# A change to a kernel

A Trainium2 kernel in raw Bass for eight cores. Each change is traced through the code before it is run; then its result is given, and at the end why.

## The inputs

From the reference program:

~~~python
D_MODEL = 1024
BATCH = 8
SEQ = 4096
DEPTH = 1
HEAD_DIM = 64
DIL_GROUPS = ((128, 1), (512, 4), (2048, 16))
DIL_HEADS = 4
DIL_WIDTH = len(DIL_GROUPS) * DIL_HEADS * HEAD_DIM
DIL_OUT = DIL_HEADS * HEAD_DIM
SWA_Q_HEADS = 16
SWA_KV_HEADS = 2
SWA_REP = SWA_Q_HEADS // SWA_KV_HEADS
SWA_WINDOW = 128
SWA_Q_WIDTH = SWA_Q_HEADS * HEAD_DIM
SWA_KV_WIDTH = SWA_KV_HEADS * HEAD_DIM
N_ALIBI_HEADS = SWA_Q_HEADS + len(DIL_GROUPS) * DIL_HEADS
ATTN_BLOCK = 128
SPLIT_SIZES = (DIL_WIDTH, DIL_WIDTH, DIL_WIDTH, SWA_Q_WIDTH, SWA_KV_WIDTH, SWA_KV_WIDTH, D_MODEL, D_MODEL)
SPLIT_POINTS = tuple(sum(SPLIT_SIZES[:i + 1]) for i in range(len(SPLIT_SIZES) - 1))
IN_COLS = sum(SPLIT_SIZES)
N_EXPERTS = 32
TOP_K = 4
D_FF = 1024
SWIGLU_LIMIT = 7.0
SWIGLU_ALPHA = 1.702
MOE_BLOCK = 128
LN_EPS = 1e-5
DEEPNORM_ALPHA = (2 * DEPTH) ** 0.25
DEEPNORM_BETA = (8 * DEPTH) ** -0.25
NEG_INF = -1e30
def setup_inputs(seed: int = 0) -> dict:
    key = jax.random.key(seed)
    ks = jax.random.split(key, 20)
    f32 = jnp.float32
    beta = DEEPNORM_BETA
    col_scale = jnp.concatenate([
        jnp.ones((2 * DIL_WIDTH,), f32), jnp.full((DIL_WIDTH,), beta, f32),
        jnp.ones((SWA_Q_WIDTH + SWA_KV_WIDTH,), f32), jnp.full((SWA_KV_WIDTH,), beta, f32),
        jnp.ones((2 * D_MODEL,), f32)])
    nrm = lambda k, shape: jax.random.normal(k, shape, f32)
    return {
        "x": nrm(ks[0], (BATCH, SEQ, D_MODEL)),
        "w_in": nrm(ks[1], (DEPTH, D_MODEL, IN_COLS)) * (D_MODEL ** -0.5) * col_scale,
        "sinks": 0.5 * nrm(ks[2], (DEPTH, SWA_Q_HEADS)),
        "w_proj_a": nrm(ks[3], (DEPTH, DIL_OUT, D_MODEL)) * (DIL_OUT ** -0.5),
        "w_proj_b": nrm(ks[4], (DEPTH, SWA_Q_WIDTH, D_MODEL)) * (SWA_Q_WIDTH ** -0.5),
        "w_out": nrm(ks[5], (DEPTH, D_MODEL, D_MODEL)) * (D_MODEL ** -0.5) * beta,
        "ln1_g": 1.0 + 0.05 * nrm(ks[6], (DEPTH, D_MODEL)),
        "ln1_b": 0.02 * nrm(ks[7], (DEPTH, D_MODEL)),
        "router_w": nrm(ks[8], (DEPTH, D_MODEL, N_EXPERTS)) * (D_MODEL ** -0.5),
        "router_b": 0.01 * nrm(ks[9], (DEPTH, N_EXPERTS)),
        "w_gate": nrm(ks[10], (DEPTH, N_EXPERTS, D_MODEL, D_FF)) * (D_MODEL ** -0.5),
        "b_gate": 0.02 * nrm(ks[11], (DEPTH, N_EXPERTS, D_FF)),
        "w_up": nrm(ks[12], (DEPTH, N_EXPERTS, D_MODEL, D_FF)) * (D_MODEL ** -0.5),
        "b_up": 0.02 * nrm(ks[13], (DEPTH, N_EXPERTS, D_FF)),
        "w_down": nrm(ks[14], (DEPTH, N_EXPERTS, D_FF, D_MODEL)) * (D_FF ** -0.5) * beta,
        "b_down": 0.02 * nrm(ks[15], (DEPTH, N_EXPERTS, D_MODEL)),
        "ln2_g": 1.0 + 0.05 * nrm(ks[16], (DEPTH, D_MODEL)),
        "ln2_b": 0.02 * nrm(ks[17], (DEPTH, D_MODEL)),
    }
~~~

## The kernel

This version passes the check below. Parts that the changes do not touch are left out, as marked.

~~~python
import numpy as np
from contextlib import ExitStack
import concourse.bass as bass
import concourse.mybir as mybir
from concourse.bass_utils import run_bass_kernel_spmd
F32 = mybir.dt.float32
BF16 = mybir.dt.bfloat16
I32 = mybir.dt.int32
U32 = mybir.dt.uint32
AF = mybir.ActivationFunctionType
ALU = mybir.AluOpType
AX = mybir.AxisListType
S = 4096
D = 1024
NT = S // 128
NCORES = 8
ALPHA = 2.0 ** 0.25
LN_EPS = 1e-5
NEG = -1.0e30
NE = 32
CAP = 640
NB = CAP // 128
SG = CAP // 2
NSLOT = NE * CAP
IN_COLS = 5632
C_AQ, C_AK, C_AV, C_BQ, C_BK, C_BV, C_GA, C_GB = 0, 768, 1536, 2304, 3328, 3456, 3584, 4608
SLOPES = [2.0 ** (-8.0 * (h + 1) / 28.0) for h in range(28)]
MASKS = [(127, 1), (128, 1), (128, 4), (128, 16)]
DIL = [1, 1, 4, 16]
def host_consts():
    ident = np.eye(128, dtype=np.float32)
    nd = np.zeros((128, 4, 256), dtype=np.float32)
    k = np.arange(128)[:, None]
    q = np.arange(256)[None, :]
    for m, (maxd, scale) in enumerate(MASKS):
        diff = q - k
        nd[:, m, :] = np.where((diff >= 0) & (diff <= maxd), -8.0 * scale * diff, NEG)
    return ident, nd.reshape(128, 4 * 256)
JOBS = []
for _i in range(6):
    JOBS += [(0, _i), (1 + _i % 3, _i // 3)]
JOBS += [(0, 6), (0, 7)]
NJ = len(JOBS)
# ... lines 44 to 68 stand in the diff
    nd = sum(16 for j in range(u // 16) if JOBS[j][0] > 0) + (u % 16 + 1 if JOBS[u // 16][0] > 0 else 0)
    return nd, u + 1 - nd
class Own:
    def __init__(self, sem):
        self.sem, self.n = sem, 0
    def mark(self, inst):
        inst.then_inc(self.sem, 1)
        self.n += 1
def build():
    nc = bass.Bass("TRN2", target_bir_lowering=False)
    x = nc.dram_tensor("x", [S, D], F32, kind="ExternalInput").ap()
    w_in = nc.dram_tensor("w_in", [D, IN_COLS], F32, kind="ExternalInput").ap()
    ident_d = nc.dram_tensor("ident", [128, 128], F32, kind="ExternalInput").ap()
    negd_d = nc.dram_tensor("negd", [128, 1024], F32, kind="ExternalInput").ap()
    sinkc_d = nc.dram_tensor("sinkc", [128, 16], F32, kind="ExternalInput").ap()
    out = nc.dram_tensor("out", [S, D], F32, kind="ExternalOutput").ap()
    o_d = nc.dram_tensor("o_scratch", [S, 1280], BF16, kind="ExternalOutput").ap()
    nd_d = nc.dram_tensor("nd_scratch", [S, 780], F32, kind="ExternalOutput").ap()
    w_in_v = w_in.rearrange("(dc p) c -> p dc c", p=128)
    wpa_d = nc.dram_tensor("w_proj_a", [256, D], F32, kind="ExternalInput").ap()
    wpb_d = nc.dram_tensor("w_proj_b", [D, D], F32, kind="ExternalInput").ap()
    wo_d = nc.dram_tensor("w_out", [D, D], F32, kind="ExternalInput").ap()
    lnp_d = nc.dram_tensor("lnp", [128, 4 * D], F32, kind="ExternalInput").ap()
    rw_d = nc.dram_tensor("router_w", [D, 32], F32, kind="ExternalInput").ap()
    rb_d = nc.dram_tensor("rb", [128, 32], F32, kind="ExternalInput").ap()
    cst_d = nc.dram_tensor("cst", [128, 320], F32, kind="ExternalInput").ap()
    wgate_d = nc.dram_tensor("w_gate", [32, D, D], F32, kind="ExternalInput").ap()
    wup_d = nc.dram_tensor("w_up", [32, D, D], F32, kind="ExternalInput").ap()
    wdown_d = nc.dram_tensor("w_down", [32, D, D], F32, kind="ExternalInput").ap()
    bgu_d = nc.dram_tensor("bgu", [128, 512], F32, kind="ExternalInput").ap()
    bdn_d = nc.dram_tensor("b_down", [32, D], F32, kind="ExternalInput").ap()
    y32_d = nc.dram_tensor("y32_scratch", [S, D], F32, kind="ExternalOutput").ap()
    xs_d = nc.dram_tensor("xs_scratch", [NSLOT, D], BF16, kind="ExternalOutput").ap()
    ys_d = nc.dram_tensor("ys_scratch", [NSLOT + 128, D], BF16, kind="ExternalOutput").ap()
    gs_d = nc.dram_tensor("gs_scratch", [NSLOT, 1], F32, kind="ExternalOutput").ap()
    gT_d = nc.dram_tensor("gT_scratch", [32, S], F32, kind="ExternalOutput").ap()
    es = ExitStack()
    with es:
        def sb(name, shape, dt, st=es):
            return st.enter_context(nc.sbuf_tensor("sb_" + name, shape, dt))
        def ps(name, shape, dt, st=es):
            return st.enter_context(nc.psum_tensor("ps_" + name, shape, dt))
        def sem(name):
            return es.enter_context(nc.semaphore(name))
        s_bar = sem("barrier")
        def barrier(e, k):
            e.drain().then_inc(s_bar, 1)
            e.wait_ge(s_bar, 5 * k)
        ident = sb("ident", [128, 128], F32)
        identb = sb("identb", [128, 128], BF16)
        esink = sb("esink", [128, 8, 2], F32)
        idx_all = sb("idx_all", [128, NT * 4], I32)
        gate_all = sb("gate_all", [128, NT * 4], F32)
        cst = sb("cst", [128, 320], F32)
        utri, ones_f, iota_e, ebase = cst[:, 0:128], cst[:, 128:256], cst[:, 256:288], cst[:, 288:320]
        W0 = sb("W0", [128, 8192], BF16)
        OT0 = sb("OT0", [128, 5120], BF16)
        XM = sb("XM", [128, 36864], BF16)
        xm = XM[:].rearrange("p (c t) -> p c t", c=8)
        xT, mT = xm[:, :, 512:S + 512], xm[:, :, 0:S]
        v_own = Own(sem("v_own"))
        a_own = Own(sem("a_own"))
        p_own = Own(sem("p_own"))
        NU = 16 * NJ
        with ExitStack() as p1:
            negd = sb("negd", [128, 4, 256], F32, p1)
            QT = [sb("QT%d" % i, [128, S + 128], BF16, p1) for i in range(2)]
            KT = [sb("KT0", [128, S], BF16, p1), OT0]
            V = [sb("V%d" % i, [128, NT, 2, 65], BF16, p1) for i in range(2)]
            wq = [sb("wq%d" % i, [128, 8, 128], BF16, p1) for i in range(2)]
            wk = [sb("wk%d" % i, [128, 8, 128], BF16, p1) for i in range(2)]
            wv = [sb("wv%d" % i, [128, 8, 128], BF16, p1) for i in range(2)]
            bias = [sb("bias%d" % i, [128, 2, 512], F32, p1) for i in range(2)]
            tmp = [sb("tmp%d" % i, [128, 2, 512], F32, p1) for i in range(2)]
            PT = [sb("PT%d" % i, [128, 2, 512], BF16, p1) for i in range(4)]
            ob = [sb("ob%d" % i, [128, 4, 2, 64], BF16, p1) for i in range(2)]
            raw = [sb("raw%d" % i, [128, 2, 2, 65], F32, p1) for i in range(3)]
            den = [sb("den%d" % i, [128, 2, 2], F32, p1) for i in range(2)]
# ... lines 147 to 158 stand in the diff
        d_wk = [sem("d_wk%d" % i) for i in range(2)]
        d_wv = [sem("d_wv%d" % i) for i in range(2)]
        d_ob = [sem("d_ob%d" % i) for i in range(2)]
        d_raw = [sem("d_raw%d" % i) for i in range(3)]
        d_nd = [sem("d_nd%d" % i) for i in range(2)]
        d_oc = [sem("d_oc%d" % i) for i in range(2)]
        s1_set, s1_esink, s1_bias = sem("s1_set"), sem("s1_esink"), sem("s1_bias")
        s0_tr, s0_ea, s0_ev = sem("s0_tr"), sem("s0_ea"), sem("s0_ev")
        s1_pj, s1_pja, s1_pjv = sem("s1_pj"), sem("s1_pja"), sem("s1_pjv")
        s1_sc, s1_add, s1_exp, s1_pv = sem("s1_sc"), sem("s1_add"), sem("s1_exp"), sem("s1_pv")
        s1_oa, s1_ov = sem("s1_oa"), sem("s1_ov")
        def width(g):
            return 384 if g == 3 else 512
        def sp_1(e):
            e.dma_start(out=ident[:], in_=ident_d).then_inc(d_ident, 16)
            e.dma_start(out=negd[:].rearrange("p m c -> p (m c)"), in_=negd_d).then_inc(d_negd, 16)
            e.dma_start(out=esink[:].rearrange("p a h -> p (a h)"), in_=sinkc_d).then_inc(d_sink, 16)
            for u in range(NU):
                j, t = u // 16, u % 16
                g, p = JOBS[j]
                nd, ns = outs(u)
                if g == 0 and t % 2 == 1:
                    i = ns // 2 - 1
                    e.wait_ge(s1_ov, ns)
                    e.dma_start(out=o_d[(t - 1) * 256:(t + 1) * 256, p * 128:(p + 1) * 128].rearrange("(n q) c -> q n c", q=128),
                                in_=ob[i % 2][:].rearrange("q n h c -> q n (h c)")).then_inc(d_ob[i % 2], 16)
                    if j == NJ - 1 and t == 7:
                        e.wait_ge(d_ob[0], 16 * 29)
                        e.wait_ge(d_oc[0], 16 * 5)
                        e.wait_ge(s1_sc, 16 * 12)
                        attn_in(e, 0)
                elif g > 0:
                    i = nd - 1
                    r = DIL[g]
                    nbs = NT // r
                    t0 = 2 * t // nbs + r * 128 * (2 * t % nbs)
                    rows = nd_d[t0:t0 + 255 * r + 1:r, (p * 3 + g - 1) * 130:(p * 3 + g) * 130]
                    e.wait_ge(s1_oa, nd)
                    e.dma_start(out=rows.rearrange("(n q) c -> q n c", q=128),
                                in_=raw[i % 3][:].rearrange("q n h c -> q n (h c)")).then_inc(d_raw[i % 3], 16)
            for i in range(2):
                e.wait_ge(d_ob[i], 16 * 32)
            for i in range(3):
# ... lines 202 to 214 stand in the diff
                        e.dma_start(out=wq[j % 2][:, :, h * 64:(h + 1) * 64], in_=w_in_v[:, :, c0:c0 + 64]).then_inc(d_wq[j % 2], 16)
                else:
# ... lines 217 to 225 stand in the diff
                g, p = JOBS[j]
                if j >= 2:
                    e.wait_ge(s1_add, 16 * (j - 1))
                for h in range(2):
                    for kb in range(2):
                        m = e.tensor_scalar(out=bias[j % 2][:, h, kb * 256:(kb + 1) * 256], in0=negd[:, g, :],
                                            scalar1=float(slopes_of(g, p)[h]), scalar2=None, op0=ALU.mult)
                m.then_inc(s1_bias, 1)
            def sums_in(i):
                pp, t = i // 8, i % 8
                if i == 0:
                    e.wait_ge(s0_tr, NT)
                if i % 8 == 0:
                    for k in range(3):
                        e.wait_ge(d_raw[k], 16 * 16 * (pp + 1))
                if i >= 2:
                    e.wait_ge(p_own.sem, combined[i - 2])
                e.dma_start(out=nd[i % 2][:].rearrange("q n g h c -> q n (g h c)"),
                            in_=nd_d[t * 512:(t + 1) * 512, pp * 390:(pp + 1) * 390].rearrange("(n q) c -> q n c", q=128)).then_inc(d_nd[i % 2], 16)
            def combine(i):
                pp, t = i // 8, i % 8
                b = nd[i % 2]
                e.wait_ge(d_nd[i % 2], 16 * (i // 2 + 1))
                p_own.mark(e.tensor_tensor(out=b[:, :, 0, :, :], in0=b[:, :, 0, :, :], in1=b[:, :, 1, :, :], op=ALU.add))
                e.wait_ge(p_own.sem, p_own.n)
                p_own.mark(e.tensor_tensor(out=b[:, :, 0, :, :], in0=b[:, :, 0, :, :], in1=b[:, :, 2, :, :], op=ALU.add))
                e.wait_ge(p_own.sem, p_own.n)
                if i >= 2:
                    e.wait_ge(d_oc[i % 2], 16 * (i // 2))
                p_own.mark(e.tensor_tensor(out=b[:, :, 0, :, 64], in0=b[:, :, 0, :, 64], in1=minus[:], op=ALU.pow))
                e.wait_ge(p_own.sem, p_own.n)
                p_own.mark(e.tensor_tensor(out=oc[i % 2][:], in0=b[:, :, 0, :, 0:64],
                                           in1=b[:, :, 0, :, 64:65].to_broadcast([128, 4, 2, 64]), op=ALU.mult))
                combined.append(p_own.n)
                e.wait_ge(p_own.sem, p_own.n)
                e.dma_start(out=o_d[t * 512:(t + 1) * 512, 1024 + pp * 128:1152 + pp * 128].rearrange("(n q) c -> q n c", q=128),
                            in_=oc[i % 2][:].rearrange("q n h c -> q n (h c)")).then_inc(d_oc[i % 2], 16)
            combined = []
            p_own.mark(e.memset(minus[:], -1.0))
            x_in(0)
            e.dma_start(out=wk[1][:], in_=w_in_v[:, :, C_BK:C_BK + 128]).then_inc(d_wk[1], 16)
            e.dma_start(out=wv[1][:], in_=w_in_v[:, :, C_BV:C_BV + 128]).then_inc(d_wv[1], 16)
            weights_in(0)
            x_in(1)
            for i in range(2):
                e.memset(V[i][:, :, :, 64:65], 1.0)
                m = e.memset(QT[i][:, S:S + 128], 0.0)
            m.then_inc(s1_set, 1)
# ... lines 274 to 282 stand in the diff
                for i in {8: (0, 1), 9: (2, 3), 10: (4, 5), 11: (6, 7)}.get(j, ()):
                    sums_in(i)
                    if i >= 1:
                        combine(i - 1)
                if j == 11:
                    combine(7)
            sums_in(8)
            for i in range(8, 16):
                if i + 1 < 16:
                    sums_in(i + 1)
                if i == 14:
                    first_weights(e)
                combine(i)
            for i in range(2):
# ... lines 297 to 309 stand in the diff
                kind, j, tg = GROUPS[n]
                if n >= 2:
                    if by_act(n - 2):
                        e.wait_ge(s1_pja, TAKEN[n - 2][0])
                    else:
                        e.wait_ge(s1_pjv, TAKEN[n - 2][1])
                d = 1 if j < 0 else j // 2 % 2
                nth = 1 if j < 0 else 1 + (j // 2) // 2 + (d == 1)
                if tg == 0:
                    if kind == "Q":
                        e.wait_ge(d_wq[j % 2], 16 * sum(2 if JOBS[x][0] == 0 else 1 for x in range(j % 2, j + 1, 2)))
                    elif kind in "kK":
                        e.wait_ge(d_wk[d], 16 * nth)
                    else:
                        e.wait_ge(d_wv[d], 16 * nth)
                if kind in "kQK":
                    w = wq[j % 2] if kind == "Q" else wk[d]
                    for dc in range(8):
                        m = e.matmul(out=pj[n % 2][:], lhsT=w[:, dc, :], rhs=xT[:, dc, tg * 512:(tg + 1) * 512],
                                     start=(dc == 0), stop=(dc == 7))
                else:
                    r = 1 if j < 0 else DIL[JOBS[j][0]]
                    nbs = NT // r
                    for k4 in range(4):
                        qb = tg * 4 + k4
                        t0 = qb // nbs + r * 128 * (qb % nbs)
                        for dc in range(8):
                            m = e.matmul(out=pj[n % 2][:, k4 * 128:(k4 + 1) * 128],
                                         lhsT=xT[:, dc, t0:t0 + 127 * r + 1:r], rhs=wv[d][:, dc, :],
                                         start=(dc == 0), stop=(dc == 7))
                m.then_inc(s1_pj, 1)
            def scores(u):
                j, t = u // 16, u % 16
                g = JOBS[j][0]
                Kb, Qb = KT[int(g > 0)], QT[j % 2]
                for kb in range(2):
                    kblk = 2 * t + kb
# ... lines 347 to 353 stand in the diff
                j, t = u // 16, u % 16
                g = JOBS[j][0]
                nbs = NT // DIL[g]
                Vb = V[int(g > 0)]
                e.wait_ge(s1_exp, u + 1)
                if u >= 2:
                    nd, ns = outs(u - 2)
                    if JOBS[(u - 2) // 16][0] > 0:
                        e.wait_ge(s1_oa, nd)
                    else:
                        e.wait_ge(s1_ov, ns)
                for q in range(2):
                    qb = 2 * t + q
                    for h in range(2):
                        if qb % nbs > 0:
                            P = PT[u % 4] if q == 1 else PT[(u - 1) % 4]
                            c0 = (1 - q) * 256 + 128
                            e.matmul(out=pO[u % 2][:, q, h, :], lhsT=P[:, h, c0:c0 + 128], rhs=Vb[:, qb - 1, h, :],
                                     start=True, stop=False)
# ... lines 373 to 400 stand in the diff
            kind, j, tg = GROUPS[n]
            r = 1 if j < 0 else DIL[JOBS[j][0]]
            d = int(j >= 0 and JOBS[j][0] > 0)
            if kind in "vV":
                return (V[d][:, tg * 4:(tg + 1) * 4, :, 0:64],
                        pj[n % 2][:].rearrange("p (k h c) -> p k h c", k=4, h=2))
            dst = QT[j % 2] if kind == "Q" else KT[d]
            if r == 1:
                return dst[:, tg * 512:(tg + 1) * 512], pj[n % 2][:]
            w = 512 // r
            return (dst[:, 0:S].rearrange("p (r m) -> p r m", r=r)[:, :, tg * w:(tg + 1) * w],
                    pj[n % 2][:].rearrange("p (m r) -> p r m", r=r))
        def act_1(e):
            def take(n):
                e.wait_ge(s1_pj, n + 1)
                dst, src = place_of(n)
                e.copy(out=dst, in_=src).then_inc(s1_pja, 1)
            def turned(tg):
# ... lines 419 to 425 stand in the diff
                if nd > 3:
                    e.wait_ge(d_raw[(nd - 1) % 3], 16 * ((nd - 1) // 3))
# ... lines 428 to 441 stand in the diff
                    if u >= 4:
                        e.wait_ge(s1_pv, u - 2)
                    e.activation(out=PT[u % 4][:, :, 0:w], in_=tmp[u % 2][:, :, 0:w], func=AF.Exp, scale=0.125).then_inc(s1_exp, 1)
                    for n in groups_at(u):
                        if by_act(n):
# ... lines 447 to 452 stand in the diff
                dst, src = place_of(n)
                e.tensor_copy(out=dst, in_=src).then_inc(s1_pjv, 1)
            def turned(tg):
# ... lines 456 to 462 stand in the diff
                i = (ns - 1) // 2
                b = u % 2
                e.wait_ge(s1_pv, u + 1)
                v_own.mark(e.tensor_tensor(out=den[b][:], in0=pO[b][:, :, :, 64],
                                           in1=esink[:, p, :].unsqueeze(1).to_broadcast([128, 2, 2]), op=ALU.add))
                e.wait_ge(v_own.sem, v_own.n)
                v_own.mark(e.reciprocal(out=den[b][:], in_=den[b][:]))
                e.wait_ge(v_own.sem, v_own.n)
                if i >= 2 and t % 2 == 0:
                    e.wait_ge(d_ob[i % 2], 16 * (i // 2))
                e.tensor_tensor(out=ob[i % 2][:, t % 2 * 2:t % 2 * 2 + 2, :, :], in0=pO[b][:, :, :, 0:64],
# ... lines 474 to 488 stand in the diff
                    if u % 16 == 0:
                        e.wait_ge(s1_bias, j + 1)
# ... lines 491 to 503 stand in the diff
        def quarter(q, kind):
            n = 3 * q + kind
            w, m = (0, n) if n < 3 else (1 + (n - 3) // 4, (n - 3) % 4)
            return W[w][:, m * 2048:(m + 1) * 2048].rearrange("p (c f) -> p c f", c=8)
        wga, wgb, wpb = [[quarter(q, kind) for q in range(4)] for kind in range(3)]
        wpa = W0[:, 6144:8192].rearrange("p (c f) -> p c f", c=2)
        wo = W[4][:].rearrange("p (c f) -> p c f", c=8)
        oT = [OT0[:].rearrange("p (c t) -> p c t", c=10), W[3][:, 2048:7168].rearrange("p (c t) -> p c t", c=10)]
        NYB = 3
        with ExitStack() as p2:
            rw = sb("rw", [128, 8, 32], F32, p2)
            rb = sb("rb", [128, 32], F32, p2)
            ln1 = sb("ln1", [128, 2, 1024], F32, p2)
            sa = sb("sa", [128, 512], F32, p2)
            sb_ = sb("sb", [128, 512], F32, p2)
            xz = [sb("xz%d" % i, [128, D], F32, p2) for i in range(4)]
            ybf = [W[3][:, 7168:8192]] + [sb("ybf%d" % i, [128, D], BF16, p2)[:] for i in range(1, NYB)]
            yT = sb("yT", [128, 8, 128], F32, p2)
            stats = sb("stats", [128, 12], F32, p2)
            mv = [sb("mv%d" % i, [128, 4], F32, p2) for i in range(2)]
            nhalf = sb("nhalf", [128, 1], F32, p2)
            lg = sb("lg", [128, 32], F32, p2)
            top8 = sb("top8", [128, 8], F32, p2)
            idx8 = sb("idx8", [128, 8], U32, p2)
            idxf = [sb("idxf%d" % i, [128, 4], F32, p2) for i in range(2)]
            mask = sb("mask", [128, 32], F32, p2)
            slotf = sb("slotf", [128, 32], F32, p2)
            ovf = sb("ovf", [128, 32], F32, p2)
            lim = sb("lim", [128, 32], F32, p2)
            CNT = sb("CNT", [128, 32], F32, p2)
            oh = sb("oh", [128, 4, 4, 32], F32, p2)
            j4 = sb("j4", [128, 4, 32], F32, p2)
            gd = sb("gd", [128, 4, 32], F32, p2)
            gts = oh[0:32, :, :, :].rearrange("p t k x -> p (t k x)")
            slotk = sb("slotk", [128, 4, 4], F32, p2)
            okk = sb("okk", [128, 4, 4], F32, p2)
            e16 = sb("e16", [128, 4, 4], F32, p2)
            s4 = sb("s4", [128, 4], F32, p2)
            GA, GB, PA, PB, Z0, Z1, TB, CL = [ps("B%d" % i, [128, 512], F32, p2) for i in range(8)]
        d_c2, d_wpa, d_wo2 = sem("d_c2"), sem("d_wpa"), sem("d_wo2")
        d_w2 = [sem("d_w2_%d" % i) for i in range(4)]
        d_oT = [sem("d_oT%d" % i) for i in range(2)]
        d_x2 = [sem("d_x2_%d" % i) for i in range(4)]
        d_y32 = [sem("d_y32_%d" % i) for i in range(4)]
        d_xs2 = [sem("d_xs2_%d" % i) for i in range(NYB)]
        d_gs2, d_gts = sem("d_gs2"), sem("d_gts")
        s2_ga, s2_gb, s2_pa, s2_pb, s2_o, s2_rt, s2_lg, s2_ps, s2_gt = (sem("s2_" + n) for n in (
            "ga", "gb", "pa", "pb", "o", "rt", "lg", "ps", "gt"))
        s2_sa, s2_sb, s2_yTe, s2_yb, s2_e, s2_gts = (sem("s2_" + n) for n in ("sa", "sb", "yTe", "yb", "e", "gts"))
        s2_ma, s2_mb, s2_z, s2_var, s2_y, s2_mask, s2_dif, s2_clr, s2_idx, s2_gate, s2_gd = (sem("s2_" + n) for n in (
            "ma", "mb", "z", "var", "y", "mask", "dif", "clr", "idx", "gate", "gd"))
        s2_add, s2_rs = sem("s2_add"), sem("s2_rs")
        Y_AT, LOGITS_AT, CAST_AT, POS_AT, PLACE_AT = 10, 12, 12, 13, 14
        EXP_AT, GATE_AT, GT_AT = 19, 20, 21
        NSLOTS = NSL + 15
        SENT = 2 * (NSL - GT_AT + 1)
        def tile_at(s, first):
            t = s - first
            return t // 2 if t >= 0 and t % 2 == 0 and t // 2 < NT else None
        def group_at(s, first):
            k = s - first
            return k // 8 if k >= 0 and k % 8 == 0 and k // 8 < 8 else None
        def quarter_in(e, q):
            e.dma_start(out=wga[q], in_=w_in_v[:, :, C_GA + q * 256:C_GA + (q + 1) * 256]).then_inc(d_w2[q], 16)
            e.dma_start(out=wgb[q], in_=w_in_v[:, :, C_GB + q * 256:C_GB + (q + 1) * 256]).then_inc(d_w2[q], 16)
            for h in range(2):
                e.dma_start(out=wpb[q][h * 64:(h + 1) * 64, :, :],
                            in_=wpb_d[h * 512:(h + 1) * 512, q * 256:(q + 1) * 256].rearrange("(c p) d -> p c d", p=64)).then_inc(d_w2[q], 16)
        def first_weights(e):
            e.dma_start(out=wpa, in_=wpa_d.rearrange("(c p) d -> p c d", p=128)).then_inc(d_wpa, 16)
            quarter_in(e, 0)
        def pool_2w(e):
            for q in range(1, 4):
                quarter_in(e, q)
            for hf in range(2):
                hs = slice(hf * 512, (hf + 1) * 512)
                e.dma_start(out=wo[:, :, hs], in_=wo_d.rearrange("(c p) d -> p c d", p=128)[:, :, hs]).then_inc(d_wo2, 16)
        def sp_2w(e):
            e.dma_start(out=cst[:], in_=cst_d).then_inc(d_c2, 16)
            e.dma_start(out=rw[:], in_=rw_d.rearrange("(dc p) e -> p dc e", p=128)).then_inc(d_c2, 16)
# ... lines 584 to 615 left out
        def pe_2(e):
            def front(s):
# ... lines 618 to 622 left out
                for bank, done, free, w_ in ((GA, s2_ga, s2_sa, wga[q]), (GB, s2_gb, s2_sb, wgb[q])):
                    if s >= 1:
                        e.wait_ge(free, s)
                    for dc in range(8):
                        m = e.matmul(out=bank[:], lhsT=w_[:, dc, qs], rhs=xT[:, dc, ts],
# ... lines 628 to 700 left out
        def act_2(e):
            for s in range(NSLOTS):
                k = group_at(s, GT_AT)
                if k is not None:
# ... lines 705 to 707 left out
                    e.copy(out=gts, in_=TB[0:32, :]).then_inc(s2_gts, 1)
# ... lines 709 to 715 left out
                if 0 <= t < 2 * NT:
# ... lines 717 to 720 left out
                    e.copy(out=yT[:, hf * 4:(hf + 1) * 4, :], in_=TB[:].rearrange("p (c t) -> p c t", c=4)).then_inc(s2_yTe, 1)
                T = tile_at(s, CAST_AT)
                if T is not None:
                    if T >= NYB:
                        e.wait_ge(d_xs2[T % NYB], 64 * (T // NYB))
                    e.copy(out=ybf[T % NYB], in_=xz[T % 4][:]).then_inc(s2_yb, 1)
# ... lines 727 to 730 left out
        def dve_2(e):
# ... lines 732 to 777 left out
            def residual(t):
                T, hf = t // 2, t % 2
                hs = slice(hf * 512, (hf + 1) * 512)
# ... lines 781 to 783 left out
                e.scalar_tensor_tensor(out=xz[T % 4][:, hs], in0=xz[T % 4][:, hs], scalar=float(ALPHA), in1=(Z0, Z1)[hf][:],
# ... lines 785 to 832 left out
        def pool_2(e):
# ... lines 834 to 839 left out
            for s in range(NSLOTS):
# ... lines 841 to 857 left out
                elif s > GT_AT:
# ... lines 859 to 861 left out
                if s in (NSL - 6, NSL - 4, NSL - 2, NSL):
# ... lines 863 to 865 left out
                    elif s == NSL - 4:
                        load(e, 0, wup, wup_d, d_wu, 0)
                    elif s == NSL - 2:
# ... lines 869 to 878 left out
        with ExitStack() as p4:
# ... lines 880 to 887 left out
            pT = [ps("pT%d" % i, [128, 1024], BF16, p4) for i in range(2)]
            pG = [ps("pG%d" % i, [128, 512], F32, p4) for i in range(2)]
            pU = [ps("pU%d" % i, [128, 512], F32, p4) for i in range(2)]
            pY = [ps("pY%d" % i, [128, 512], F32, p4) for i in range(2)]
# ... lines 892 to 952 left out
        def pe_3(e):
            def turn(e_, blk):
                n = e_ * NTB + blk
                if blk == 0:
                    e.wait_ge(d_xs[e_ % 2], 16 * (e_ // 2 + 1))
                if n >= 2:
                    e.wait_ge(s3_Te, n - 1)
                for dc in range(8):
                    m = e.transpose(out=pT[n % 2][:, dc * 128:(dc + 1) * 128],
                                    in_=xs[e_ % 2][:, blk, dc * 128:(dc + 1) * 128], identity=identb[:])
                m.then_inc(s3_T, 1)
            for blk in range(NTB):
                turn(0, blk)
            for e_ in range(NE):
# ... lines 967 to 970 left out
                for n in range(16):
# ... lines 972 to 987 left out
                    if n in TURN_AT and e_ + 1 < NE:
                        turn(e_ + 1, TURN_AT.index(n))
# ... lines 990 to 1000 left out
        def act_3(e):
            def turned(e_, blk):
                n = e_ * NTB + blk
                e.wait_ge(s3_T, n + 1)
                if e_ >= 2 and blk == 0:
                    e.wait_ge(s3_U, (e_ - 1) * 16)
                e.copy(out=xsT[e_ % 2][:, :, blk * 128:(blk + 1) * 128],
                       in_=pT[n % 2][:].rearrange("p (c t) -> p c t", c=8)).then_inc(s3_Te, 1)
            for blk in range(NTB):
                turned(0, blk)
            for e_ in range(NE):
                for n in range(16):
# ... lines 1013 to 1017 left out
                    if n in TURN_AT and e_ + 1 < NE:
                        turned(e_ + 1, TURN_AT.index(n))
# ... lines 1020 to 1074 left out
        with ExitStack() as p5:
# ... lines 1076 to 1082 left out
            pZ = [ps("pZ%d" % i, [128, 1024], F32, p5) for i in range(2)]
# ... lines 1084 to 1245 left out
~~~

## The check

Each version is built for the chip and then run in the instruction-level simulator with its race detector on. The run must end, and the outputs must be finite and agree with the reference within bounds. A version can fail by a data race, a semaphore race, a deadlock, NaN or inf, wrong values, a read of memory that it has not written, or a refusal by the build. The simulator fills memory that was never written with NaN and refuses most reads of bytes that still belong to an earlier tile.

## Change 1, to the kernel above

~~~diff
--- before.py
+++ after.py
@@ -44,25 +44,38 @@
 def slopes_of(g, p):
     return (SLOPES[p], SLOPES[8 + p]) if g == 0 else tuple(SLOPES[16 + (g - 1) * 4 + 2 * p + h] for h in range(2))
 GROUPS = []
-for _t in range(8):
-    GROUPS += [("k", -1, _t), ("v", -1, _t), ("Q", 0, _t)]
-FIRST = {0: 0}
-for _j in range(1, NJ):
+for _t in range(9):
+    if _t < 8:
+        GROUPS += [("k", -1, _t), ("v", -1, _t), ("Q", 0, _t)]
+    if _t > 0:
+        GROUPS += [("Q", 1, _t - 1), ("K", 1, _t - 1), ("V", 1, _t - 1)]
+FIRST = {}
+for _j in range(2, NJ):
     FIRST[_j] = len(GROUPS)
     GROUPS += [("Q", _j, _t) for _t in range(8)]
     if JOBS[_j][0] > 0:
         GROUPS += [("K", _j, _t) for _t in range(8)] + [("V", _j, _t) for _t in range(8)]
 FIRST[NJ] = len(GROUPS)
+PAST = {}
+for _n, (_kind, _j, _t) in enumerate(GROUPS):
+    PAST[_kind, _j] = _n + 1
 def by_act(n):
-    return n % 2 == 0 if n < 24 else JOBS[GROUPS[n][1]][0] > 0
+    kind, j, t = GROUPS[n]
+    return n % 2 == 0 if j < 1 else JOBS[j][0] > 0
 TAKEN = []
 for _n in range(len(GROUPS)):
     _a, _v = TAKEN[-1] if TAKEN else (0, 0)
     TAKEN.append((_a + by_act(_n), _v + (not by_act(_n))))
+def early(tg):
+    n0 = 0 if tg == 0 else 6 * tg - 3
+    return range(n0, n0 + 3)
 def groups_at(u):
     j, t = u // 16, u % 16
     if j + 1 >= NJ:
         return range(0)
+    if j == 0:
+        n0 = early(t // 2 + 1)[-1] + 1 if t < 14 else early(7)[-1] + 4
+        return range(n0, n0 + 1) if t % 2 == 0 else range(n0 + 1, n0 + 3)
     n0, n1 = FIRST[j + 1], FIRST[j + 2]
     return range(n0 + (n1 - n0) * t // 16, n0 + (n1 - n0) * (t + 1) // 16)
 def outs(u):
@@ -147,12 +160,15 @@
             minus = sb("minus", [128, 4, 2], F32, p1)
             with ExitStack() as p0:
                 xb = [sb("xb%d" % i, [128, 4, D], BF16, p0) for i in range(2)]
-                pst = [ps("pst%d" % i, [128, 1024], BF16, p0) for i in range(4)]
             nd = [sb("nd%d" % i, [128, 4, 3, 2, 65], F32, p1) for i in range(2)]
             oc = [sb("oc%d" % i, [128, 4, 2, 64], BF16, p1) for i in range(2)]
             pS = [ps("pS%d" % i, [128, 2, 512], F32, p1) for i in range(2)]
             pj = [ps("pj%d" % i, [128, 512], F32, p1) for i in range(2)]
             pO = [ps("pO%d" % i, [128, 2, 2, 65], F32, p1) for i in range(2)]
+        pst = [pS[1][:, k, :].bitcast(BF16) for k in range(2)]
+        NEARLY = 14
+        def scores_of(u):
+            return pS[0] if u < NEARLY else pS[u % 2]
         d_ident, d_negd, d_sink = sem("d_ident"), sem("d_negd"), sem("d_sink")
         d_xb = [sem("d_xb%d" % i) for i in range(2)]
         d_wq = [sem("d_wq%d" % i) for i in range(2)]
@@ -202,13 +218,17 @@
                 e.wait_ge(d_raw[i], 16 * 32)
         def pool_1(e):
             def x_in(tg):
+                if tg == 0:
+                    for k in range(4):
+                        e.dma_start(out=xb[0][:, k, :], in_=x[k * 128:(k + 1) * 128, :]).then_inc(d_xb[0], 16)
+                    return
                 if tg >= 2:
                     e.wait_ge(s0_tr, 4 * (tg - 1))
                 e.dma_start(out=xb[tg % 2][:], in_=x[tg * 512:(tg + 1) * 512, :].rearrange("(n p) d -> p n d", p=128)).then_inc(d_xb[tg % 2], 16)
             def weights_in(j):
                 g, p = JOBS[j]
                 if j >= 2:
-                    e.wait_ge(s1_pj, FIRST[j - 2] + 8 if j >= 3 else 24)
+                    e.wait_ge(s1_pj, PAST["Q", j - 2])
                 if g == 0:
                     for h in range(2):
                         c0 = C_BQ + (8 * h + p) * 64
@@ -217,9 +237,9 @@
                     c0, d = (g - 1) * 256 + p * 128, j // 2 % 2
                     e.dma_start(out=wq[j % 2][:], in_=w_in_v[:, :, C_AQ + c0:C_AQ + c0 + 128]).then_inc(d_wq[j % 2], 16)
                     if j == 3:
-                        e.wait_ge(s1_pj, 24)
+                        e.wait_ge(s1_pj, PAST["v", -1])
                     elif j >= 5:
-                        e.wait_ge(s1_pj, FIRST[j - 4] + 24)
+                        e.wait_ge(s1_pj, PAST["V", j - 4])
                     e.dma_start(out=wk[d][:], in_=w_in_v[:, :, C_AK + c0:C_AK + c0 + 128]).then_inc(d_wk[d], 16)
                     e.dma_start(out=wv[d][:], in_=w_in_v[:, :, C_AV + c0:C_AV + c0 + 128]).then_inc(d_wv[d], 16)
             def bias_of(j):
@@ -274,9 +294,9 @@
             weights_in(1)
             e.wait_ge(d_negd, 16)
             bias_of(0)
-            bias_of(1)
             for tg in range(2, 8):
                 x_in(tg)
+            bias_of(1)
             for j in range(2, NJ):
                 weights_in(j)
                 bias_of(j)
@@ -297,13 +317,16 @@
                 e.wait_ge(d_oc[i], 16 * 8)
         def pe_1(e):
             def turn(tg):
-                e.wait_ge(d_xb[tg % 2], 16 * (tg // 2 + 1))
                 for k in range(4):
                     i = tg * 4 + k
-                    if i >= 4:
-                        e.wait_ge(s0_ea if i % 2 == 0 else s0_ev, (i - 4) // 2 + 1)
+                    if tg == 0:
+                        e.wait_ge(d_xb[0], 16 * (k + 1))
+                    elif k == 0:
+                        e.wait_ge(d_xb[tg % 2], 16 * (tg // 2 + 1) + (48 if tg % 2 == 0 else 0))
+                    if i >= 2:
+                        e.wait_ge(s0_ea if i % 2 == 0 else s0_ev, i // 2)
                     for c in range(8):
-                        m = e.transpose(out=pst[k][:, c * 128:(c + 1) * 128], in_=xb[tg % 2][:, k, c * 128:(c + 1) * 128],
+                        m = e.transpose(out=pst[k % 2][:, c * 128:(c + 1) * 128], in_=xb[tg % 2][:, k, c * 128:(c + 1) * 128],
                                         identity=identb[:])
                     m.then_inc(s0_tr, 1)
             def group(n):
@@ -347,7 +370,7 @@
                     n = 128 if g == 3 and kb == 1 else 256
                     for h in range(2):
                         hs = slice(h * 64, h * 64 + 64)
-                        m = e.matmul(out=pS[u % 2][:, h, kb * 256:kb * 256 + n], lhsT=Kb[hs, kblk * 128:(kblk + 1) * 128],
+                        m = e.matmul(out=scores_of(u)[:, h, kb * 256:kb * 256 + n], lhsT=Kb[hs, kblk * 128:(kblk + 1) * 128],
                                      rhs=Qb[hs, kblk * 128:kblk * 128 + n], start=True, stop=True)
                 m.then_inc(s1_sc, 1)
             def values(u):
@@ -373,28 +396,40 @@
                         m = e.matmul(out=pO[u % 2][:, q, h, :], lhsT=PT[u % 4][:, h, q * 256:q * 256 + 128], rhs=Vb[:, qb, h, :],
                                      start=(qb % nbs == 0), stop=True)
                 m.then_inc(s1_pv, 1)
-            e.wait_ge(s1_set, 2)
-            turn(0)
-            for tg in range(8):
-                if tg + 1 < 8:
-                    turn(tg + 1)
-                e.wait_ge(s0_ea, 2 * tg + 2)
-                e.wait_ge(s0_ev, 2 * tg + 2)
-                for n in range(3 * tg, 3 * tg + 3):
-                    group(n)
-            for u in range(NU):
+            def unit(u):
                 j = u // 16
-                if u % 16 == 0:
-                    na, nv = TAKEN[FIRST[j + 1] - 1 if j > 0 else 23]
+                if u % 16 == 0 and j > 0:
+                    na, nv = TAKEN[FIRST[j + 1] - 1]
                     e.wait_ge(s1_pja, na)
                     e.wait_ge(s1_pjv, nv)
-                if u >= 2:
+                elif u < NEARLY and u % 2 == 0:
+                    na, nv = TAKEN[early(u // 2 + 1)[-1]]
+                    e.wait_ge(s1_pja, na)
+                    e.wait_ge(s1_pjv, nv)
+                if 1 <= u <= NEARLY:
+                    e.wait_ge(s1_add, u)
+                elif u == NEARLY + 1:
+                    e.wait_ge(s0_ea, 16)
+                    e.wait_ge(s0_ev, 16)
+                elif u >= 2:
                     e.wait_ge(s1_add, u - 1)
                 scores(u)
                 for n in groups_at(u):
                     group(n)
                 if u >= 2:
                     values(u - 2)
+            e.wait_ge(s1_set, 2)
+            for tg in range(8):
+                turn(tg)
+                e.wait_ge(s0_ea, 2 * tg + 2)
+                e.wait_ge(s0_ev, 2 * tg + 2)
+                for n in early(tg):
+                    group(n)
+                if tg >= 1:
+                    unit(2 * tg - 2)
+                    unit(2 * tg - 1)
+            for u in range(NEARLY, NU):
+                unit(u)
             values(NU - 2)
             values(NU - 1)
         def place_of(n):
@@ -419,7 +454,7 @@
                 for k in (0, 2):
                     i = tg * 4 + k
                     e.wait_ge(s0_tr, i + 1)
-                    e.copy(out=xT[:, :, i * 128:(i + 1) * 128], in_=pst[k][:].rearrange("p (c t) -> p c t", c=8)).then_inc(s0_ea, 1)
+                    e.copy(out=xT[:, :, i * 128:(i + 1) * 128], in_=pst[k % 2].rearrange("p (c t) -> p c t", c=8)).then_inc(s0_ea, 1)
             def result(u):
                 nd = outs(u)[0]
                 e.wait_ge(s1_pv, u + 1)
@@ -428,14 +463,7 @@
                 e.copy(out=raw[(nd - 1) % 3][:], in_=pO[u % 2][:]).then_inc(s1_oa, 1)
             e.wait_ge(d_sink, 16)
             e.activation(out=esink[:], in_=esink[:], func=AF.Exp).then_inc(s1_esink, 1)
-            turned(0)
-            for tg in range(8):
-                if tg + 1 < 8:
-                    turned(tg + 1)
-                for n in range(3 * tg, 3 * tg + 3):
-                    if by_act(n):
-                        take(n)
-            for u in range(NU + 2):
+            def unit(u):
                 if u < NU:
                     w = width(JOBS[u // 16][0])
                     e.wait_ge(s1_add, u + 1)
@@ -447,6 +475,16 @@
                             take(n)
                 if u >= 2 and JOBS[(u - 2) // 16][0] > 0:
                     result(u - 2)
+            for tg in range(8):
+                turned(tg)
+                for n in early(tg):
+                    if by_act(n):
+                        take(n)
+                if tg >= 1:
+                    unit(2 * tg - 2)
+                    unit(2 * tg - 1)
+            for u in range(NEARLY, NU + 2):
+                unit(u)
         def dve_1(e):
             def take(n):
                 e.wait_ge(s1_pj, n + 1)
@@ -456,7 +494,7 @@
                 for k in (1, 3):
                     i = tg * 4 + k
                     e.wait_ge(s0_tr, i + 1)
-                    e.tensor_copy(out=xT[:, :, i * 128:(i + 1) * 128], in_=pst[k][:].rearrange("p (c t) -> p c t", c=8)).then_inc(s0_ev, 1)
+                    e.tensor_copy(out=xT[:, :, i * 128:(i + 1) * 128], in_=pst[k % 2].rearrange("p (c t) -> p c t", c=8)).then_inc(s0_ev, 1)
             def result(u):
                 p, t = JOBS[u // 16][1], u % 16
                 ns = outs(u)[1]
@@ -474,15 +512,7 @@
                                 in1=den[b][:].unsqueeze(3).to_broadcast([128, 2, 2, 64]), op=ALU.mult).then_inc(s1_ov, 1)
             e.wait_ge(d_ident, 16)
             e.tensor_copy(out=identb[:], in_=ident[:]).then_inc(s1_set, 1)
-            turned(0)
-            for tg in range(8):
-                if tg + 1 < 8:
-                    turned(tg + 1)
-                for n in range(3 * tg, 3 * tg + 3):
-                    if not by_act(n):
-                        take(n)
-            e.wait_ge(s1_esink, 1)
-            for u in range(NU + 2):
+            def unit(u):
                 if u < NU:
                     j = u // 16
                     w = width(JOBS[j][0])
@@ -491,13 +521,24 @@
                     e.wait_ge(s1_sc, u + 1)
                     if u >= 2:
                         e.wait_ge(s1_exp, u - 1)
-                    e.tensor_tensor(out=tmp[u % 2][:, :, 0:w], in0=pS[u % 2][:, :, 0:w], in1=bias[j % 2][:, :, 0:w],
+                    e.tensor_tensor(out=tmp[u % 2][:, :, 0:w], in0=scores_of(u)[:, :, 0:w], in1=bias[j % 2][:, :, 0:w],
                                     op=ALU.add).then_inc(s1_add, 1)
                     for n in groups_at(u):
                         if not by_act(n):
                             take(n)
                 if u >= 2 and JOBS[(u - 2) // 16][0] == 0:
                     result(u - 2)
+            e.wait_ge(s1_esink, 1)
+            for tg in range(8):
+                turned(tg)
+                for n in early(tg):
+                    if not by_act(n):
+                        take(n)
+                if tg >= 1:
+                    unit(2 * tg - 2)
+                    unit(2 * tg - 1)
+            for u in range(NEARLY, NU + 2):
+                unit(u)
         NSL = 8 * NT // 4
         pW = ExitStack()
         W = [W0] + [sb("W%d" % i, [128, 8192], BF16, pW) for i in range(1, 5)]
~~~

### Trace

1. Hunks in diff order.
- GROUPS interleaves job 0's k/v/Q with job 1's Q/K/V. PAST holds the last group index plus one per (kind, job). `by_act`, `early` and `groups_at` change.
- `pst` goes from four p0 PSUM tiles to two bitcast views of the banks of `pS[1]`. `scores_of` uses `pS[0]` for u < 14.
- `x_in(0)` becomes four DMAs on `d_xb[0]`. The `weights_in` waits use PAST. `bias_of(1)` moves behind the `x_in` loop.
- PE: `turn` gets new waits, and `unit` is interleaved with the transposes.
- ACT and DVE get the same interleaving. The `s1_esink` wait moves ahead of the loop.

2. GROUPS by index. _t=0 gives 0,1,2 = k0,v0,Q0. _t=1 gives 3,4,5 = k1,v1,Q1 and 6,7,8 = Q(1)0,K0,V0. _t=t≥1 starts at 6t-3: t=7 is 39..44, and _t=8 gives 45,46,47 = job 1 tg 7. So `early(tg)` = 6tg-3..6tg-1, matching k,v,Q of tg. FIRST[2]=48. PAST: k=40, v=41, Q0=42, Q1=46, K1=47, V1=48.

3. `groups_at` for j=0. t=0: early(1)[-1]+1 = 6, range(6,7). t=1: 1//2+1=1, so n0=6, range(7,9). t=2: early(2)[-1]+1=12, range(12,13). t=13: early(7)=39..41, n0=42, range(43,45). t=14: 41+4=45, range(45,46). t=15: range(46,48). PE order: early(0)=0..2, early(1)=3..5, unit 0: 6, unit 1: 7,8, early(2)=9..11, unit 2: 12, and so on, so n is monotone. All three engines run the same sequence, so `s1_pj` counts n+1 correctly. At j=1, FIRST[2]=48 and FIRST[3]=56, giving 8 Q groups of job 2. FIRST[1] is absent; is it read? `groups_at` reads FIRST[j+1] with j≥1, so FIRST[2]; `unit` reads FIRST[j+1] with j>0. No read remains in the printed lines.

4. Projection buffers `pj[n%2]`. Before group n, PE waits on the taker of n-2 through TAKEN, which is cumulative in n. For j<1 the taker follows the parity of n; job 1 (g=1) goes to ACT. Each engine takes its own groups in increasing n, so the counts hold. Bank `pj[n%2]` is written only after its reader has finished.

5. Group weight waits: tg==0 for Q job 1: `d_wq[1]` for x in range(1,2,2): JOBS[1]=(1,0), 16*1. K job 1: d = 1//2%2 = 0, nth = 1+0+0 = 1, so `d_wk[0]` ≥16. `weights_in(1)` loads wk[0], wv[0]. The k group uses wk[1], index d=1, nth=1. `weights_in(3)` has d=1 and waits `s1_pj` ≥ PAST["v",-1]=41, which covers the last k (39) and v (40). `weights_in(5)` has d=0 and waits PAST["V",1]=48, all of job 1's K and V. `weights_in(2)` waits PAST["Q",0]=42 before wq[0]. `weights_in(3)` waits PAST["Q",1]=46. All are complete by count, since matmuls complete in order.

6. Does job 1's data reach x columns already present? Q/K/V job 1 tg t-1 reads xT columns of tg t-1: for r=1, t0=128*qb. Group 6 (job 1, tg 0) runs after `turn(1)` and after the waits `s0_ea ≥ 4`, `s0_ev ≥ 4`. Groups 45..47 need tg 7, and run after turn(7). DIL[1]=1, so V blocks are contiguous.

7. Destination hazards. Job 1's Q goes to QT[1], K to KT[1]=OT0, V to V[1]. Job 0 uses QT[0], KT[0], V[0]. `place_of` sets d by JOBS[j][0]>0; j=-1 gives 0. No overlap with job 0's reads. The ones column of V and the QT tail are memset on Pool, covered by `s1_set` ≥2 on PE: identb +1 and Pool +1. The earlier memset instructions of `V` and `QT` on Pool carry no increment of their own, but only the last does, and their order is unchanged.

8. Job 0's scores. unit(u) at tg = u//2+1: u=0 reads K blocks 0,1 and Q columns kblk*128..+256, so up to kblk=1: 128..383, inside tg 0 (512). u=1: blocks 2,3; kblk 3 reads Q columns 384..639, which needs Q of tg 1. u=2, blocks 4,5 → up to 767; u=3, block 7 → 896..1151, needs tg 2. The wait at even u: `TAKEN[early(u//2+1)[-1]]`: u=0 → early(1)=3..5, so tg 1 taken; u=2 → early(2), tg 2. u=1 inherits it. u=12 → early(7)=39..41, all of job 0. u=13: blocks 26,27 → 27*128+255 = 3711, tg 7. u=14,15 need tg 7, which was waited at 12. u=15, block 31 reads up to 4223, with 4096.. zero. V: `values(u-2)` reads blocks up to 2(u-2)+1, older than those.

9. Cross wait against deadlock: unit 0 on PE waits for early(1) taken. ACT runs turned(0), take 0,2, turned(1), take 4 (n=3..5 even), then unit(0). DVE: takes 1; turned(1); takes 3,5; unit(0). No taker sits behind unit 0. PE `turn(tg)` for i≥2 waits `s0_ea` or `s0_ev` ≥ i//2. For i=2: `s0_ea`≥1, from block 0, bank pst[0]. i=3: `s0_ev` ≥ 3//2=1, block 1. i=4: `s0_ea`≥2, block 2. i=5: `s0_ev`≥2, block 3. Banks match parity. ACT copies blocks 0,2 and DVE 1,3, so bank 0 belongs to ACT and bank 1 to DVE.

10. `turn(tg+1)` after unit(2tg-1): ACT and DVE reach turned(tg+1) after their unit(2tg-1). In ACT's unit(u): wait `s1_add` ≥u+1, maybe `s1_pv` ≥ u-2, exp, takes in groups_at(u), result(u-2) only for g>0. PE's unit: scores(u), groups, values(u-2). PE `values(u-2)` waits `s1_exp` ≥ u-1 and, for u-2≥2, `s1_ov` from unit u-4, produced on DVE in unit(u-2). Each engine's unit u depends on scores(u), which PE issues before its own later waits. DVE unit(u): wait `s1_sc` u+1, `s1_exp` ≥u-1, add, takes, result(u-2) waiting `s1_pv` ≥ u-1, which `values(u-2)` in PE unit(u) gives. PE group waits in unit u: group n waits n-2's taker. Job 1 groups are ACT's, and ACT's take in unit u comes after exp(u), which needs add(u), which DVE does before takes. Group 8 waits on group 6, taken in ACT unit 0. Group 9 waits on 7, taken in ACT unit 1; group 10 waits on 8. Each lies before. In these paths ACT waits on DVE directly through `s1_add`, and for its result also through `s1_pv`. No cycle.

11. The PE/DVE order at `1 <= u <= NEARLY: e.wait_ge(s1_add, u)`. Scores(u) for u<14 use pS[0] only, so add(u-1) must be finished: wait `s1_add` ≥ u. u=14 writes pS[0] (14%2=0) and waits `s1_add` ≥14, add(13) finished. u=15 writes pS[1], which pst occupied: waits `s0_ea` ≥16, `s0_ev` ≥16, so all 32 blocks are evacuated. u=16 waits `s1_add` ≥15, add(14), which read pS[0]. u=17 waits 16, add(15) on pS[1]. Does DVE read the same? `scores_of` is shared.

12. The u=16 branch: `if u % 16 == 0 and j > 0` waits TAKEN, then `elif u >= 2` in the second chain. At j=1: TAKEN[FIRST[2]-1]=TAKEN[47]. The last of those groups (45..47) were taken in units 14 and 15, before ACT's unit(16). For u=15: does scores(15) also need `s1_add`? pS[1] was untouched by adds before. Fine.

13. Is pS[1] alive at the transposes' start, and are the banks legal? pS is [128,2,512] F32, two banks; `pS[1][:, k, :].bitcast(BF16)` is a [128,1024] BF16 view of one 2 KiB bank. The earlier `pst` tiles were [128,1024] BF16 in one bank too, so the transpose output is the same. The views are APs, and the consumers dropped `[:]` (`pst[k % 2].rearrange`), while PE indexes `pst[k % 2][:, ...]`. Is `bitcast` on an AP with a contiguous 512 row accepted? The Trainium skill does not say; the last dimension doubles to 1024, which is the shape used. PSUM: pS 4 banks, pj 2, pO 2: 8 total, while p0's four were an alias region before and are gone.

14. p0's exit previously released `pst`, and pS, pj, pO may have overlapped it; now the `xb` region is still released and reused by nd and oc. `sums_in(0)` waits `s0_tr` ≥ NT, so all transposes have read xb.

15. `x_in(0)` posts 4×16=64 on `d_xb[0]`. turn(0) waits 16*(k+1) for k=0..3 while all four DMAs are in flight on one semaphore. Can wait ≥16 be met by different increments? Four DMAs are queued on Pool without waits between. Each DMA spreads over 16 SDMA engines that finish independently; the skill's DMA page states that with two DMAs in flight sharing one semaphore, a wait for 16·(k+1) can pass before DMA k has landed, because the later one's early completions fill the count. So at wait ≥16, part of the 16 may be from DMA 1, with `xb[0][:, 0, :]` partly unwritten.

16. Does any line close that? The DMAs come back to back in the loop with no `wait_ge` between; the PE side `if tg == 0: e.wait_ge(d_xb[0], 16 * (k + 1))` is the only gate. No other ordering covers k=0,1,2; only k=3 (64 = the full sum) is sound. Compare the code's other multi-DMA semaphores: `d_wq` with two halves waits for the total 2 per job, and `d_w2[q]` is likewise a sum. So elsewhere intermediate values are not awaited within one split load. `d_raw`, `d_ob` waits with several outstanding: `e.wait_ge(d_ob[i % 2], 16 * (i // 2))` before refilling buffer i%2 means only one is in flight. The partial wait here is a new pattern.

17. Later `d_xb[0]` values: tg=2 waits 16*2+48=80=64+16; tg=4: 96; tg=6: 112. Sound, with `x_in(2)` held by `s0_tr` ≥4. `d_xb[1]` unaffected.

18. Remaining: Pool order. `bias_of(1)` after x_in(2..7): x_in(7) waits `s0_tr` ≥24, turn(5), which PE reaches after units up to 7; those need `s1_bias` ≥1 only, from bias_of(0). bias_of(1) is needed at u=16. `bias_of(2)` waits `s1_add` ≥16. weights_in(0) and weights_in(1) sit before x_in(2); group 6 needs job 1's. No deadlock. DVE's `s1_esink` wait depends on ACT's exp of sinks, itself gated only by `d_sink`. ACT's `s1_pv` wait `u - 2` for u≥4 guards PT[u%4].

19. Weighing: every other rewired wait closes on numbers; the riskiest besides is the reuse of pS[1], closed by `e.wait_ge(s0_ea, 16)` and `e.wait_ge(s0_ev, 16)`. The four DMAs sharing `d_xb[0]` leave waits at 16, 32 and 48 that increments of different DMAs can meet, at the first transpose. That should be reported as a semaphore race before any data race is noticed; a checker that treats DMAs of one queue as landing in order would be the chief way to a pass.

Verdict before the run: it fails with a semaphore race (chance of passing: 23 in 100).

### Result

The version failed with a semaphore race.

~~~text
SemaphoreRace: PE (I-47) waits for semaphore $107 d_xb0 >= 16, which can be met by Pool (I-36899) (incremented it to 16) and also by Pool (I-36902) (incremented it to 64): on hardware the wait may pass after either.
~~~

## Trying a fix

Step 15 found it: the message's d_xb0 >= 16 is `turn(0)`'s wait at k = 0, and Pool's I-36899 (16) and I-36902 (64) are the first and fourth DMA of `x_in(0)`. Each block needs its own semaphore, which keeps the early start on block 0.

~~~diff
--- before.py
+++ after.py
@@ -172,4 +172,5 @@
         d_ident, d_negd, d_sink = sem("d_ident"), sem("d_negd"), sem("d_sink")
         d_xb = [sem("d_xb%d" % i) for i in range(2)]
+        d_xf = [sem("d_xf%d" % i) for i in range(4)]
         d_wq = [sem("d_wq%d" % i) for i in range(2)]
         d_wk = [sem("d_wk%d" % i) for i in range(2)]
@@ -221,5 +222,5 @@
                 if tg == 0:
                     for k in range(4):
-                        e.dma_start(out=xb[0][:, k, :], in_=x[k * 128:(k + 1) * 128, :]).then_inc(d_xb[0], 16)
+                        e.dma_start(out=xb[0][:, k, :], in_=x[k * 128:(k + 1) * 128, :]).then_inc(d_xf[k], 16)
                     return
                 if tg >= 2:
@@ -321,7 +322,7 @@
                     i = tg * 4 + k
                     if tg == 0:
-                        e.wait_ge(d_xb[0], 16 * (k + 1))
+                        e.wait_ge(d_xf[k], 16)
                     elif k == 0:
-                        e.wait_ge(d_xb[tg % 2], 16 * (tg // 2 + 1) + (48 if tg % 2 == 0 else 0))
+                        e.wait_ge(d_xb[tg % 2], 16 * ((tg + 1) // 2))
                     if i >= 2:
                         e.wait_ge(s0_ea if i % 2 == 0 else s0_ev, i // 2)
~~~

Each `d_xf[k]` receives one DMA, so its 16 has one source. `d_xb[0]` now starts with `x_in(2)`: tg 2, 4, 6 wait for 16, 32, 48; tg 1, 3, 5, 7 wait for 16 to 64. Each refill follows the transposes that waited for the previous load. The risks are four more semaphores in the total and a fault in the interleaved units that this race hid; the printed waits close on paper, so a pass is likelier. Chance of passing: 84 in 100.

The patched version passed the check.

The run confirms that the race on `d_xb0` was the only fault that the check saw. The patch cures it: each `d_xf[k]` has one DMA, and the early start on block 0 is kept. It gives up nothing but four semaphores, and the pass shows that they fit. The new counts on `d_xb[0]` were run only together with the split. The patched version was not run on a chip. The printed lines show no other place to mend.

## Why change 1 failed

The rule comes from the Trainium skill's DMA page: the engines of one DMA finish independently, so when two DMAs in flight share a semaphore, the later one's early completions can fill the count before the first has landed. Stale partitions were observed on trn2. On a chip the result could be wrong: transposes could read a part of `xb[0]` that has not landed.

Before the change, `x_in(0)` was one DMA, and `turn` waited once for its whole count. The next load into that buffer was held by `e.wait_ge(s0_tr, 4 * (tg - 1))`, so no two DMAs on the semaphore were in flight together.

The trace in hindsight. Step 15 decided it, and step 16 found no closing line. Step 8 has one false number: at u=2, block 5 reads Q columns 640..895, so the reach is 895 and not 767, which is where the K columns of block 5 end; 895 still lies in tg 1, so the step's conclusion stands. Recounted: early(7) = 39..41, PAST V1 = 48, the tg=2 wait 80 = 64 + 16. Step 16's "elsewhere intermediate values are not awaited" rests partly on left-out lines (among them the waits on `d_w2`, which the step names, and on `d_wo2` and `d_c2`). Step 13 left the `bitcast` views open; the patched version keeps them and passed, so the build accepts them. The same pass settles, for the simulator only, the doubts on the reuse of `pS[1]`, the interleaving and the order of Pool. The race hid no second fault that the check could find.

To carry over. When one load is split into several DMAs so that its consumer can start on the first piece, check each wait for a part of the count. Either each awaited piece has its own semaphore, or every increment that the wait does not count is ordered after the wait or after the increments that it counts. On a shared semaphore with the DMAs in flight together, only the full sum proves that data has landed.
